# A change to a kernel

A Trainium2 kernel in raw Bass. Each change is traced through the code before it is run; then its result is given, and at the end why.

## The inputs

From the reference program:

~~~python
D_MODEL = 1024
BATCH = 1
SEQ = 512
DEPTH = 1
D_MIX = D_MODEL
DN_WIDTH = D_MIX // 2
DN_HEAD_K = 128
DN_HEAD_V = 128
DN_HEADS = DN_WIDTH // DN_HEAD_V
CONV_WIDTH = 4
CHUNK = 64
DF_WIDTH = D_MIX - DN_WIDTH
DF_HEAD_QK = 64
DF_HEAD_V = 2 * DF_HEAD_QK
DF_HEADS = DF_WIDTH // DF_HEAD_V
Q_BLOCK = 128
EPS = 1e-6
DN_QK = DN_HEADS * DN_HEAD_K
DN_V = DN_HEADS * DN_HEAD_V
DF_QK = DF_HEADS * 2 * DF_HEAD_QK
DF_V = DF_HEADS * DF_HEAD_V
COL_SIZES = (DN_QK, DN_QK, DN_V, DN_V, DN_HEADS, DN_HEADS, DF_QK, DF_QK, DF_V, DF_V)
IN_COLS = sum(COL_SIZES)
COL_OFFSETS = tuple(int(o) for o in np.cumsum(COL_SIZES)[:-1])
N_META = 16
D_FF = 2816
RET_HEADS = 4
RET_DK = 256
RET_DV = 512
RET_CHUNK = 128
ATT_HEADS = 8
ATT_DH = 128
IDX_HEADS = 8
IDX_DH = 64
TOPK_MAX = 256
DSA_QBLOCK = 32
ROPE_THETA = 10000.0
RET_QK = RET_HEADS * RET_DK
RET_V = RET_HEADS * RET_DV
ATT_W = ATT_HEADS * ATT_DH
IDX_Q = IDX_HEADS * IDX_DH
D_IN = sum(IN_SPLITS)
_drawn_inputs = setup_inputs
def setup_inputs(seed=0):
    out = dict(first_inputs(seed))
    for name, value in second_inputs(seed + 1).items():
        if name != "x":
            out[name + "_2"] = value
    return out
def setup_inputs(seed=0):
    import zlib
    import numpy as np
    out = dict(_drawn_inputs(seed))
    spreads = {}
    factors = {'q_gain': 2.765,
     'k_gain': 3.041,
     'lambda_q1': 8.0,
     'lambda_k1': 8.0,
     'lambda_k2': 21.64,
     'df_out_gain': 2.93,
     'ffn1_norm_2': 5.893,
     'mix_norm_2': 4.23,
     'ffn2_norm_2': 7.811,
     'final_norm_2': 8.269,
     'lambda_q2': 3.98}
    for name, (base, spread) in spreads.items():
        noise = np.random.default_rng([zlib.crc32(name.encode()), seed]).standard_normal(out[name].shape)
        drawn = base * np.exp(spread * noise) if base else spread * noise
        out[name] = __import__('jax').numpy.asarray(drawn.astype(out[name].dtype))
    for name, factor in factors.items():
        out[name] = (out[name] * factor).astype(out[name].dtype)
    return out
~~~

## The kernel

This version passes the check below. Parts that the changes do not touch are left out, as marked.

~~~python
from contextlib import ExitStack
import numpy as np
import concourse.bass as bass
from concourse import mybir
F32 = mybir.dt.float32
F32R = mybir.dt.float32r
ALU = mybir.AluOpType
ACT = mybir.ActivationFunctionType
AX = mybir.AxisListType
P = 128
D = 1024
KD = D // P
T = 512
M = 16
TT = M + T
HALF = TT // 2
TQ = slice(M, TT)
NQ = T // P
# ... lines 19 to 36 left out
ATT_H = 8
K_TOP = 128
SLOTS = 4
RING = 4
LO_PIECES = 4
SQUARES_BEFORE_LAST = 1 + KD + 2 * 2 * KD + RET_H * 8
LAST_COLS = [(0, 256), (256, T)]
# ... lines 44 to 46 left out
def results():
    r = []
    add = lambda key, blocks=0: r.append((key, blocks))
# ... lines 50 to 63 left out
        for key in aside_results(point):
# ... lines 65 to 114 left out
        for key, blocks in done_beside(s):
            add(key, blocks)
    for key, blocks in done_beside(IX_STEPS):
        add(key, blocks)
    for j in range(KD):
        add(("ga", j), 1)
    for s in range(ATT_STEPS + 3):
        if s >= 3:
            add(("AV", s - 3))
        if 2 <= s < ATT_STEPS + 2:
            add(("AP", s - 2))
        if s < ATT_STEPS:
            add(("AS", s))
        for key, blocks in filled(s):
            add(key, blocks)
    for j in range(KD):
        add(("ao", j), 1)
    for hd in range(RET_H):
        if hd:
# ... lines 134 to 184 left out
    for count, first, last in STRETCHES:
# ... lines 186 to 203 left out
HO_POINT = {**{n: POINTS * (n + 1) + 2 for n in range(NQ - 1)}, **{4 + j: DF_START + 8 * j + 15 for j in range(3)}}
# ... lines 205 to 210 left out
def norm_at(p, stage):
    return [i for i in range(8) if norm_point(i) + stage == p]
# ... lines 213 to 228 left out
ATT_STEPS = ATT_H * NQ
PAIR_STEPS = 2 * NQ
# ... lines 231 to 240 left out
HEADS_EARLY = ATT_H - 2
def att_step(s):
    pair, r = divmod(s, PAIR_STEPS)
    return pair, r % 2, r // 2
def att_head(s):
    pair, j, _ = att_step(s)
# ... lines 247 to 253 left out
    for key, _ in projection_keys(g):
# ... lines 255 to 272 left out
        cost, places, before = sum(u[3] for u in todo), PAIR_STEPS, 0
# ... lines 274 to 284 left out
ROTATED = [k for k, _ in RESULTS if k[0] in ("ik", "iq", "aq", "ak")]
TURNED = {k: i + 1 for i, k in enumerate(ROTATED)}
PLACE = {}
# ... lines 288 to 335 left out
BLOCK = {}
# ... lines 337 to 339 left out
    BLOCK[_key] = _b
# ... lines 341 to 351 left out
BLOCKS = _b
BLOCKS_PADDED = -(-BLOCKS // RING) * RING
# ... lines 354 to 379 left out
N_KEPT = CONST["causal"][1]
# ... lines 381 to 406 left out
class Own:
    def __init__(self, engine, sem):
        self.engine, self.sem, self.count, self.last = engine, sem, 0, None
    def own(self, ins):
        self.count += 1
        ins.then_inc(self.sem, 1)
        self.last = (self.sem, self.count)
    def sig(self, ins, sem, value):
        ins.then_inc(sem, 1)
        self.last = (sem, value)
    def sync(self):
        self.engine.wait_ge(*self.last)
def build(nc, w_dram, x_dram, meta_dram, const_dram, small_dram, rot_dram, dec_dram, out_dram):
    with ExitStack() as ctx:
        def sb(name, shape, dt=F32, scope=ctx):
            return scope.enter_context(nc.sbuf_tensor(name, shape, dt))
        def sem(name):
            return ctx.enter_context(nc.semaphore(name))
        w_raw = [sb(f"w_raw{i}", [P, 1024]) for i in range(RING)]
        w_hi = [sb(f"w_hi{i}", [P, 1024], F32R) for i in range(RING)]
        w_lo = [sb(f"w_lo{i}", [P, 1024], F32R) for i in range(RING)]
        h = sb("h", [P, KD, TT])
        const = sb("const", [P, N_KEPT])
# ... lines 430 to 433 left out
        xt = [sb(f"xt{i}", [P, TT]) for i in range(2)]
# ... lines 435 to 448 left out
        with ExitStack() as scope:
            fb = lambda name, shape, dt=F32, scope=scope: sb(name, shape, dt, scope)
            qkv = fb("qkv", [P, 12, T])
            dsz = fb("dsz", [P, 4, T])
            dqk = fb("dqk", [P, 8, T])
            dv = fb("dv", [P, NQ, T])
            with ExitStack() as after:
                mixed_hi = fb("mixed_hi", [P, KD, T], F32R, after)
                mixed_lo = fb("mixed_lo", [P, KD, T], F32R, after)
            state0 = fb("state", [P, 4, P])
            work = [fb(f"dn_{name}", [P, 4, P]) for name in DN_WORK[:-2]]
            work += [x[:, 0:T].rearrange("p (h c) -> p h c", h=4) for x in xt]
            Sx = [[fb(f"score{i}{c}", [P, T]) for c in range(2)] for i in range(2)]
            Pm = [Sx[i][0] for i in range(2)]
            PTs = fb("prob_t", [P, T])
            sz = qkv[:, 4:12, 0:2 * P].rearrange("p (a j) t -> p a j t", a=2)
            mx = [fb(f"mx{i}", [P, 2]) for i in range(2)]
            sums_ = [fb(f"sum{i}", [P, 2]) for i in range(2)]
            ab = fb("ab", [P, NQ, 8])
            tA = fb("tA", [P, NQ, 4])
            tB = fb("tB", [P, NQ, 4])
            beta = fb("beta", [P, NQ, 4])
            g = fb("g", [P, NQ, 4])
            g_chunk = fb("g_chunk", [P, 2, NQ, 4])
            nea = fb("nea", [P, 4])
            sm = fb("sm", [P, 4, NQ, 4])
# ... lines 475 to 480 stand in the diff
            f_lo = sb("f_lo", [P, KF, TT], F32R, scope)
        with ExitStack() as mix:
            mb = lambda name, shape, dt=F32, scope=mix: sb(name, shape, dt, scope)
            x2_hi = mb("x2_hi", [P, KD, TT], F32R)
            x2_lo = mb("x2_lo", [P, KD, TT], F32R)
            with ExitStack() as scope:
                aq = [mb("aq0", [P, 2, T], F32, scope)]
# ... lines 488 to 491 left out
            ga = ya[:GATES_KEPT] + [buffer[:, 0:T] for buffer in (*xt, rs[GATE_RS])]
            xm = mb("few_tokens", [P, KD, 48], F32R)
            with ExitStack() as att:
                with ExitStack() as scope:
                    iq = mb("iq", [P, 4, T], F32, scope)
                aq += [mb("aq1", [P, 2, T], F32, att)]
                av += [mb("av1", [P, NQ, 2 * P], F32, att)]
                ak = [mb(f"ak{i}", [P, 2, TT], F32, att) for i in range(2)]
# ... lines 500 to 502 left out
                with ExitStack() as scope:
                    ix_rot = mb("ix_rot", [P, 2, TT], F32, scope)
                    ik = mb("ik", [P, T], F32, scope)
                    iw = mb("iw", [P, NQ, 8], F32, scope)
# ... lines 507 to 540 left out
        s_lo = sem("w_lo_made")
        s_used = sem("w_block_used")
        s_res = sem("result_ready")
# ... lines 544 to 562 left out
        s_da = sem("delta_scalar")
        s_df = sem("diff_vector")
        s_dfp = sem("diff_prob")
        s_dfa = sem("diff_scalar")
        s_rot = sem("rotated_copy")
# ... lines 568 to 573 stand in the diff
        s_afp = sem("att_prob")
        s_afa = sem("att_scalar")
        s_athi = sem("att_hi_made")
        s_avm = sem("meta_values_low")
# ... lines 578 to 596 left out
        rv_lo, rvm = y_lo, const[:, CAUSAL:N_KEPT]
# ... lines 598 to 602 left out
        rs0, squares0 = dsz[:, 0, :], [dqk[:, k, :] for k in range(KD)]
# ... lines 604 to 618 left out
        def wait_result(eng, key):
            kind, value = READY[key]
            eng.wait_ge({"used": s_used, "summed": s_sqd, "result": s_res}[kind], value)
        def evac_at(key):
            bank, n, count = PLACE[key]
            return s_evac[bank, n], count
        def wait_evac(eng, key):
            eng.wait_ge(*evac_at(key))
        def slot(key):
            bank, n, _ = PLACE[key]
            return psum[bank // 2][:, bank % 2 * 512:(bank % 2 + n) * 512]
        DT, qg, AT, N, U, Tm, Ns_a, Ns_b, Z, kdec, kbg, u = work
# ... lines 631 to 638 left out
        def _(sp):
# ... lines 640 to 646 left out
            sp.dma_start(const[:, CAUSAL:N_KEPT], const_dram[:, CAUSAL:N_KEPT]).then_inc(s_small, 16)
            sp.dma_start(const1[:], const_dram[:, N_KEPT:N_CONST]).then_inc(s_small, 16)
            sp.dma_start(h[:, :, 0:M], meta_dram).then_inc(s_small, 16)
            with sp.Fori(1, BLOCKS_PADDED // RING) as i:
                for j in range(RING):
                    sp.wait_ge(s_lo, i * (RING * LO_PIECES) + LO_PIECES * (j + 1 - RING))
                    sp.dma_start(w_raw[j][:], w_dram[i, j]).then_inc(s_raw[j], 16)
            for a, (c0, c1) in enumerate(LAST_COLS):
                for k0, k1 in STORES[a][:1] if a == len(LAST_COLS) - 1 else STORES[a]:
                    sp.wait_ge(s_y, out_made(a, k1))
                    sp.dma_start(out_dram[:, k0:k1, c0:c1], h[:, k0:k1, M + c0:M + c1]).then_inc(s_out, 16)
        @block.scalar
        def _(act):
            A = Own(act, s_a)
            made = {"w": 0, "sq": 0, "rs": 0, "x": 0, "table": None}
            def w_split(upto):
                while made["w"] < min(upto + 1, BLOCKS_PADDED):
                    b = made["w"]
                    act.wait_ge(s_raw[b % RING], 16 * (b // RING + 1))
                    if b >= RING:
                        act.wait_ge(s_used, b - RING + 1)
                    nc.scalar.activation(w_hi[b % RING][:], w_raw[b % RING][:], ACT.Copy).then_inc(s_hi, 1)
                    made["w"] += 1
            def ahead(key, blocks=1):
                w_split(BLOCK[key] + blocks - 1 + RING - 1)
            def squares(srcs):
                for src in srcs:
# ... lines 674 to 677 left out
                    nc.scalar.activation(square[q % 2][:, 0:w], src, ACT.Square).then_inc(s_sq, 1)
# ... lines 679 to 684 left out
            def rsqrt(key, scale, w):
# ... lines 686 to 692 left out
                if w == T:
                    src, dst = slot(key)[:, 0:T], rs0 if key == ("norm", 0) else rs[r % 2][:, 0:T]
                else:
                    src = slot(key)[:].rearrange("p (a c) -> p a c", a=2)[:, :, 0:HALF]
                    dst = rs[r % 2][:].rearrange("p (a c) -> p a c", a=2)
# ... lines 698 to 708 left out
            def copy_out(key, dst, func=ACT.Copy, w=T):
                wait_result(act, key)
                src = slot(key)[:, 0:w] if w != TT else ps_all(key)
                A.sig(nc.scalar.activation(halves(dst) if w == TT else dst, src, func), *evac_at(key))
            def ffn(i, c0):
# ... lines 714 to 718 left out
                def w_next(b, g, per):
                    b += RING - 1
                    act.wait_ge(s_raw[b % RING], g * (16 * per // RING) + 16 * (b // RING + 1))
                    act.wait_ge(s_used, g * per + (b - RING + 1))
                    nc.scalar.activation(w_hi[b % RING][:], w_raw[b % RING][:], ACT.Copy).then_inc(s_hi, 1)
                made["table"] = None
                def pair(g, first):
                    for j in range(2):
                        gk = ("gate", i, first + j)
                        w_next(b0 + 2 * (first + j), g, 4)
# ... lines 729 to 731 left out
                        w_next(b0 + 2 * (first + j) + 1, g, 4)
                        act.wait_ge(s_xt, g * 2 + (m0 + first + j + 1))
                        nc.scalar.activation(f_hi[:, g * 2 + (first + j), c0:TT], xt[j][:, c0:TT], ACT.Copy).then_inc(s_xhi, 1)
                pair(0, 0)
                with act.Fori(0, KF // 2 - 1) as g:
                    pair(g, 2)
                made["x"] += KF
                made["w"] += 2 * KF
                b1 = BLOCK[("down", i, 0)]
                assert made["w"] == b1 + RING - 1
                if i == 1:
                    for j in range(KD + 1):
                        if j < KD:
                            w_split(b1 + 3 * j + RING - 1)
                        if j:
                            wait_evac(act, ("down", i, j - 1))
                            nc.scalar.activation(x_hi[:, j - 1, :], h[:, j - 1, :], ACT.Copy, scale=sml("mix_gain", j - 1)).then_inc(s_uhi, 1)
                        if j < KD:
                            w_split(b1 + 3 * j + 2 + RING - 1)
                else:
                    nc.scalar.preload_act_table_set(LN_EXP)
                    for j in range(KD - 1):
# ... lines 754 to 759 stand in the diff
                    wait_evac(act, ("down", i, 6))
            for i in range(4):
                act.dma_start(h[:, 2 * i:2 * i + 2, TQ], x_dram[:, 2 * i:2 * i + 2]).then_inc(s_x[i], 16)
                if i == 0:
                    act.dma_start(small[:], small_dram).then_inc(s_gain, 16)
            act.dma_start(const[:, 0:CAUSAL], const_dram[:, 0:CAUSAL]).then_inc(s_const, 16)
# ... lines 766 to 768 left out
            for k in range(KD):
                if k % 2 == 0:
                    act.wait_ge(s_x[k // 2], 16)
                nc.scalar.activation(mixed_hi[:, k, :], h[:, k, TQ], ACT.Copy, scale=sml("norm_gain", k)).then_inc(s_uhi, 1)
                if k == 0:
                    act.wait_ge(s_half, 16)
                    nc.scalar.activation(w_hi[0][:, 0:512], w_raw[0][:, 0:512], ACT.Copy).then_inc(s_halfhi, 1)
                elif k == 1:
                    act.wait_ge(s_raw[0], 16)
                    nc.scalar.activation(w_hi[0][:, 512:1024], w_raw[0][:, 512:1024], ACT.Copy).then_inc(s_hi, 1)
                    made["w"] = 1
            for k in range(KD):
                if k in (0, 2):
                    w_split(1 + k // 2)
                nc.scalar.activation(squares0[k], h[:, k, TQ], ACT.Square).then_inc(s_sq, 1)
            made["sq"] = KD
            w_split(RING - 1)
# ... lines 786 to 789 left out
            for j in range(8):
                key = ("qkv", j)
                w_split(BLOCK[key] + RING)
# ... lines 793 to 810 left out
            A.own(nc.scalar.activation(beta[:], ab[:, :, 0:4], ACT.Exp, scale=-1.0))
            A.sync()
            A.own(nc.scalar.activation(tA[:], tA[:], ACT.Ln, bias=1.0))
            A.sig(nc.scalar.activation(nea[:], sml("a_log", 0, 4), ACT.Exp), s_da, 1)
# ... lines 815 to 817 left out
            w_split(BLOCK[ASIDE_DENSE[0]] + RING - 1)
# ... lines 819 to 822 left out
            def dsig(ins):
                da[0] += 1
                A.sig(ins, s_da, da[0])
            point = [FIRST_POINT]
            def aside():
# ... lines 828 to 831 left out
                for key in ASIDE_DENSE:
                    if dense_done(key) == p:
# ... lines 834 to 841 left out
                        src, dst = slot(key)[:, 0:T], (dsz if name == "dz" else dqk)[:, j % 8, :]
                        if name == "z":
                            src, dst = src.rearrange("p (a t) -> p a t", a=2), sz[:, :, j, :]
# ... lines 845 to 856 stand in the diff
                    A.sync()
                    squares([dqk[:, i, :]])
                for i, first in HO_POINT.items():
                    if p == first - 1 and i < 4:
                        A.sync()
                        squares_chunk(i)
                    elif p == first - 1:
# ... lines 864 to 957 left out
            def rotate(key, half, w, heads=None):
                i = rot[0]
                wait_result(act, key)
                if i >= 2:
                    act.wait_ge(s_turned, i - 1)
# ... lines 963 to 975 left out
            for j in range(4):
# ... lines 977 to 979 left out
                if j == 0:
                    act.wait_ge(s_turned, TURNED[("ik",)])
# ... lines 982 to 985 left out
            def projected(key):
# ... lines 987 to 995 left out
                else:
                    act.wait_ge(s_turned, len(ROTATED))
# ... lines 998 to 1047 left out
            act.wait_ge(s_used, BLOCK[("av", ATT_H // 2 - 1, 1)] + 2)
# ... lines 1049 to 1058 left out
            for hd in range(RET_H):
# ... lines 1060 to 1062 left out
                for j in range(1 if hd else 2, 4):
# ... lines 1064 to 1067 left out
                    dst = square[j % 2][:, 0:T] if j < 2 else square[j % 2][:]
# ... lines 1069 to 1102 left out
                w_split(BLOCK[("rg", hd, 3)] + 1 + 3)
# ... lines 1104 to 1122 left out
            for a, (c0, c1) in enumerate(LAST_COLS):
                key = ("norm", 4 + a)
                wait_result(act, key)
                part = rs[0][:, c0:c1]
# ... lines 1127 to 1133 stand in the diff
                act.dma_start(out_dram[:, k0:k1, c0:c1], h[:, k0:k1, M + c0:M + c1]).then_inc(s_out, 16)
            act.wait_ge(s_out, 16 * sum(len(stores) for stores in STORES))
        @block.vector
        def _(dve):
            V = Own(dve, s_v)
            made = {"rs": 0, "x": 0, "acc": 0}
            def split(makers, c0=0, k0=0, hi=x_hi, lo=x_lo, ks=None):
                d0 = c0 if hi is x_hi else 0
                ks = ks or range(k0, k0 + len(makers))
                def low(m, k):
                    dve.wait_ge(s_xhi, m + 1)
                    V.sig(nc.vector.tensor_tensor(lo[:, k, d0:], xt[m % 2][:, c0:TT],
                                                  hi[:, k, d0:].bitcast(F32), ALU.subtract), s_xlo, m + 1)
                for i, maker in enumerate(makers):
# ... lines 1148 to 1150 left out
                    maker(xt[m % 2][:, c0:TT], m)
# ... lines 1152 to 1155 left out
            def model_norm(gain, c0):
                r = made["rs"]
                dve.wait_ge(s_rs, r + 1)
                split([lambda dst, m, k=k: V.sig(nc.vector.scalar_tensor_tensor(
                    dst, h[:, k, c0:TT], sml(gain, k), rs[r % 2][:, 0:TT - c0], ALU.mult, ALU.mult), s_xt, m + 1)
                    for k in range(KD)], c0)
# ... lines 1162 to 1171 stand in the diff
            V.sig(nc.vector.memset(eps[:], EPS), s_eps, 1)
            V.sig(nc.vector.memset(square[0][:, 0:T], 0.0), s_warm, 1)
            dve.wait_ge(s_gain, 16)
            for k in range(KD):
# ... lines 1176 to 1178 left out
                nc.vector.scalar_tensor_tensor(mixed_lo[:, k, :], h[:, k, TQ], sml("norm_gain", k), mixed_hi[:, k, :].bitcast(F32),
# ... lines 1180 to 1187 left out
            def normed(k):
# ... lines 1189 to 1191 left out
                V.sig(nc.vector.scalar_tensor_tensor(xt[m % 2][:, M:TT], h[:, k, TQ], sml("norm_gain", k), rs0, ALU.mult, ALU.mult),
                      s_xt, m + 1)
                made["x"] += 1
            def normed_low(k):
                dve.wait_ge(s_xhi, k + 1)
                V.sig(nc.vector.tensor_tensor(x_lo[:, k, M:TT], xt[k % 2][:, M:TT], x_hi[:, k, M:TT].bitcast(F32), ALU.subtract),
                      s_xlo, k + 1)
            def head_norm(i):
                r = made["rs"]
                dve.wait_ge(s_rs, r + 1)
                if i < 8:
                    t, gain, const_s = qkv[:, i, :], (P ** -0.5 if i < 4 else 1.0), None
                    V.sig(nc.vector.scalar_tensor_tensor(t, t, gain, rs[r % 2][:, 0:T], ALU.mult, ALU.mult), s_rsd, r + 1)
                else:
                    t = dqk[:, i - 8, :]
                    gain = sml("q_gain" if i < 12 else "k_gain")
                    V.sig(nc.vector.scalar_tensor_tensor(t, t, gain, rs[r % 2][:, 0:T], ALU.mult, ALU.mult), s_rsd, r + 1)
                    if i < 12:
                        V.sync()
                        V.own(nc.vector.tensor_scalar(t, t, 64 ** -0.5, None, ALU.mult))
                made["rs"] += 1
# ... lines 1213 to 1218 stand in the diff
                if j == 0:
                    dve.wait_ge(s_rs, 1)
                    dve.sem_inc(s_rsd, 1)
                    made["rs"] += 1
                V.own(nc.vector.tensor_tensor(ps[:, 0:T], ps[:, 0:T], rs0, ALU.mult))
# ... lines 1224 to 1234 left out
                if 3 <= j < 3 + KD:
                    normed(j - 3)
                if 4 <= j:
# ... lines 1238 to 1248 stand in the diff
            V.sync()
            V.own(nc.vector.tensor_scalar(tA[:], g[:], -1.0, None, ALU.mult))
            V.sync()
# ... lines 1252 to 1254 left out
            for i in norms_after(12):
                head_norm(i)
            dve.wait_ge(s_da, 1)
# ... lines 1258 to 1274 left out
            def per_head(name):
                return K(name).unsqueeze(1).broadcast_to([P, 4, P])
            point = [FIRST_POINT]
            def head_scaled(i, dst):
                r = made["rs"]
                dve.wait_ge(s_rs, r + 1)
                V.sig(nc.vector.scalar_tensor_tensor(dst, dqk[:, i - 4, :], sml("df_gain"), rs[r % 2][:, 0:T], ALU.mult, ALU.mult),
# ... lines 1282 to 1285 left out
                dve.wait_ge(s_rs, r + 1)
                o = qkv[:, 0:4, n * P:n * P + P]
                V.sig(nc.vector.scalar_tensor_tensor(o, o, sml("dn_gain"), heads(rs[r % 2][:, 0:T]), ALU.mult, ALU.mult), s_rsd, r + 1)
                made["rs"] += 1
# ... lines 1290 to 1302 stand in the diff
                if s is not None:
                    j, n, i = s // NQ, s % NQ, s % 2
                    w = (n + 1) * P
                    key = ("S", j, n)
# ... lines 1307 to 1342 left out
            for n in range(NQ):
# ... lines 1344 to 1354 left out
                V.own(nc.vector.tensor_scalar(DT[:], DTt[:], 0.0, None, ALU.min))
# ... lines 1356 to 1360 left out
                dve.wait_ge(s_da, 2 + 2 * n + 1)
                V.sync()
                V.own(nc.vector.tensor_tensor(N[:], N[:], DTt[:], ALU.mult))
                V.sync()
                V.own(nc.vector.tensor_tensor(Tm[:], N[:], per_head("join0"), ALU.mult))
                V.sync()
# ... lines 1367 to 1376 stand in the diff
                wait_evac(dve, ("gcb", n))
                dsig(nc.vector.tensor_tensor(qg[:], qkv[:, 0:4, tok], EG[:], ALU.mult), "qg", n)
                aside()
                for l in range(5):
# ... lines 1381 to 1383 left out
                    if l < 4:
                        dsig(nc.vector.tensor_tensor(Ns[(l + 1) % 2][:], N[:], per_head(f"join{l + 2}"), ALU.mult), f"Ns{l + 1}", n)
# ... lines 1386 to 1427 left out
            def head_out(i):
                def maker(dst, m):
                    src = qkv[:, i, :] if i < 4 else dqk[:, i - 4, :] if i in HO_POINT else dst
# ... lines 1431 to 1444 left out
                    if i < 4:
                        src, dst = (x.rearrange("p (a t) -> p a t", a=2) for x in (src, dst))
# ... lines 1447 to 1489 left out
            def ffn(i, c0):
# ... lines 1491 to 1496 left out
                def pair(g, first):
                    for j in range(2):
# ... lines 1499 to 1504 left out
                        dve.wait_ge(s_used, g * 4 + (b0 + 2 * f + 1))
                        nc.vector.tensor_tensor(qq, psg, nn, ALU.mult).then_inc(evac_in(gate, g)[0], 1)
                        dve.wait_ge(s_used, g * 4 + (b0 + 2 * f + 2))
# ... lines 1508 to 1526 left out
                def down(key, j, c, hw):
# ... lines 1528 to 1530 left out
                    src = slot(key)[:, 0:hw]
                    if hw == TT:
                        hh, src = halves(hh), ps_all(key)
# ... lines 1534 to 1557 left out
                def out_part(a, i):
                    k0, k1 = OUT_PARTS[a][i]
                    c0, c1 = LAST_COLS[a]
# ... lines 1561 to 1569 left out
                def last_down(a):
                    c0, c1 = LAST_COLS[a]
# ... lines 1572 to 1589 left out
            def rotated(key, table, dst, w, rows=slice(0, P)):
# ... lines 1591 to 1593 left out
                src = slot(key)[:, 0:T] if w == T else ps_all(key)
# ... lines 1595 to 1727 left out
            for hd in range(RET_H):
# ... lines 1729 to 1794 left out
                def ret_out(d):
                    def maker(dst, m):
# ... lines 1797 to 1799 left out
                        src = ret_y[:, d, :]
# ... lines 1801 to 1830 left out
        def _(pe):
            done = {"sq": 0, "acc": 0}
            def begin(key):
                for last in FREE[key]:
                    wait_evac(pe, last)
                return slot(key)
            def mm(out, lhsT, rhs, start, stop):
                return nc.tensor.matmul(out, lhsT, rhs, start=start, stop=stop)
# ... lines 1839 to 1855 left out
            def total(key, n, w):
# ... lines 1857 to 1861 left out
                else:
                    for a in range(2):
                        m = mm(ps[:, a * 512:a * 512 + HALF], K("ones"), square[1][:, a * HALF:a * HALF + HALF], True, True)
                m.then_inc(s_res, 1)
            def dense(key, parts, x=(x_hi, x_lo), made_before=None, order=range(KD), made=s_xlo, halfway=None):
                ps = begin(key)
                b = BLOCK[key]
                if b >= RING:
                    pe.wait_ge(s_lo, LO_PIECES * (b + 1))
                w = (w_hi[b % RING], w_lo[b % RING])
                for i, k in enumerate(order):
                    if halfway and i == KD // 2:
                        halfway()
                    if made_before is not None:
                        pe.wait_ge(made, made_before + i + 1)
                    if b < RING:
                        pe.wait_ge(s_lo, LO_PIECES * b + k * LO_PIECES // KD + 1)
                    for o0, c0, c1 in parts:
                        m = mm3(ps[:, o0:o0 + c1 - c0], (w[0][:, k * P:k * P + P], w[1][:, k * P:k * P + P]),
                                (x[0][:, k, c0:c1], x[1][:, k, c0:c1]), i == 0, i == KD - 1)
                m.then_inc(s_used, 1)
            SEQ = [(0, M, TT)]
            ALL = [(0, 0, HALF), (512, HALF, TT)]
            pe.wait_ge(s_warm, 1)
            for _ in range(WARMING):
                mm(slot(("norm", 0))[:, 0:T], square[0][:, 0:P], square[0][:, 0:T], True, True)
            unscaled = (mixed_hi, mixed_lo)
            def norm_sum():
                pe.wait_ge(s_const, 16)
                pe.wait_ge(s_acc, 1)
                mm(begin(("norm", 0))[:, 0:T], K("ones"), squares0[0], True, True).then_inc(s_res, 1)
                done["acc"] = 1
            for j in range(12):
                dense(("qkv", j), [(0, 0, T)], unscaled, made_before=0 if j == 0 else None, made=s_ulo,
# ... lines 1896 to 1911 stand in the diff
            ps = begin(("lam",))
            mm(ps[:, 0:2], K("ones")[0:64], lamt[0:64, 0:2], True, True).then_inc(s_res, 1)
            def four(key, f):
                ps = begin(key)
                for hd in range(4):
                    m = f(ps[:, hd * P:hd * P + P], hd)
                m.then_inc(s_res, 1)
            point = [FIRST_POINT]
            def aside():
                p = point[0]
                point[0] += 1
                for key, u in [unit for at, unit in zip(DENSE_POINTS, ASIDE_UNITS) if at == p]:
                    if u == 0:
                        begin(key)
                        if key[0] == "dv":
                            begin(("dv", 0))
                    b = BLOCK[key] + u // 8
                    if u % 8 == 0:
                        pe.wait_ge(s_lo, LO_PIECES * (b + 1))
                    w = (w_hi[b % RING], w_lo[b % RING])
# ... lines 1932 to 1940 left out
                    if u % 8 == 7:
                        m.then_inc(s_used, 1)
                for i in norm_at(p, 1):
# ... lines 1944 to 1950 left out
                if s is not None:
# ... lines 1952 to 1956 left out
                    m.then_inc(s_res, 1)
                e = df_at(p, 2)
                if e is not None:
# ... lines 1960 to 1964 left out
                    m.then_inc(s_res, 1)
                e = df_at(p, 3)
                if e is not None:
# ... lines 1968 to 1972 left out
                    m.then_inc(s_res, 1)
# ... lines 1974 to 1979 left out
            m.then_inc(s_res, 1)
            aside()
            for n in range(NQ):
# ... lines 1983 to 2014 left out
                for c in range(2):
# ... lines 2016 to 2023 left out
                    if c:
# ... lines 2025 to 2031 left out
                        m.then_inc(s_res, 1)
# ... lines 2033 to 2037 left out
            def out_part(j, first, last):
                key, b = ("wo", j), BLOCK[("wo", j)]
                if first == 0:
                    begin(key)
                    pe.wait_ge(s_lo, LO_PIECES * (b + 1))
# ... lines 2043 to 2048 left out
                if last == KD:
                    m.then_inc(s_used, 1)
# ... lines 2051 to 2061 left out
            def ffn(i, parts):
# ... lines 2063 to 2066 left out
                def pair(g, first):
                    for j in range(4):
# ... lines 2069 to 2074 left out
                        pe.wait_ge(s_lo, g * (4 * LO_PIECES) + LO_PIECES * (b + 1))
# ... lines 2076 to 2081 left out
                        m.then_inc(s_used, 1)
# ... lines 2083 to 2089 left out
                def down(j, g, key, parts, used=True, beside=None):
# ... lines 2091 to 2095 left out
                    for q in range(3):
# ... lines 2097 to 2099 left out
                        pe.wait_ge(s_lo, g * (12 * LO_PIECES) + LO_PIECES * (b + 1))
# ... lines 2101 to 2107 left out
                        if used:
                            m.then_inc(s_used, 1)
# ... lines 2110 to 2117 left out
                def part_sum(a, last):
                    c0, c1 = LAST_COLS[a]
# ... lines 2120 to 2122 left out
                    if last:
                        m.then_inc(s_res, 1)
                for a, (c0, c1) in enumerate(LAST_COLS):
# ... lines 2126 to 2132 left out
                    if not final:
                        m.then_inc(s_res, 1)
# ... lines 2135 to 2141 left out
            def wide(keys):
                sl = [begin(k) for k in keys]
                b = BLOCK[keys[-1]]
                for i in range(4):
                    pe.wait_ge(s_lo, LO_PIECES * (b + i + 1))
# ... lines 2147 to 2156 left out
                    m.then_inc(s_used, 1)
# ... lines 2158 to 2166 left out
            def att_out(j, first, last):
                key, b = ("ao", j), BLOCK[("ao", j)]
                if first == 0:
                    begin(key)
                    pe.wait_ge(s_lo, LO_PIECES * (b + 1))
                w = (w_hi[b % RING], w_lo[b % RING])
                for k in range(first, last):
                    wait_evac(pe, ("AV", max(s for s in range(ATT_STEPS) if att_head(s) == k)))
                    m = mm3(slot(key)[:, 0:T], (w[0][:, k * P:k * P + P], w[1][:, k * P:k * P + P]),
                            (att_hi[:, k, :], att_lo[:, k, :]), k == 0, k == KD - 1)
                if last == KD:
                    m.then_inc(s_used, 1)
            def unit(key, n, k, _):
# ... lines 2180 to 2182 left out
                if key[0] != "av":
# ... lines 2184 to 2186 left out
                    if k == 0:
                        begin(key)
                        pe.wait_ge(s_lo, LO_PIECES * (b + 1))
# ... lines 2190 to 2192 left out
                    if k == KD - 1:
                        m.then_inc(s_used, 1)
                    return
                if k == 0 and n % NQ == 0:
                    begin(key)
                b = BLOCK[("av", key[1], 1)] + k // 4
                if n == 0:
                    pe.wait_ge(s_lo, LO_PIECES * (b + 1))
                a = slice(k % 4 * 256, k % 4 * 256 + 256)
                if n == NQ:
                    pe.wait_ge(s_xm, 3)
                    m = few_rows(slot(key)[:, 0:256], k, (w_hi[b % RING][:, a], w_lo[b % RING][:, a]))
                    if k % 4 == 3:
                        m.then_inc(s_used, 1)
# ... lines 2207 to 2209 left out
                m = mm3(out, (x2_hi[:, k, tk], x2_lo[:, k, tk]), (w_hi[b % RING][:, a], w_lo[b % RING][:, a]), k == 0, k == KD - 1)
                if (n, k) == (NQ - 1, KD - 1):
                    m.then_inc(s_res, 1)
# ... lines 2213 to 2215 left out
            for s in range(IX_STEPS):
                n, j = 1 + s // 4, s % 4
                pe.wait_ge(s_turned, TURNED["iq", j])
                ps = begin(("is", n, j))
                for a in range(2):
                    r = slice(64 * a, 64 * a + 64)
                    m = mm(ps[:, a * 512:a * 512 + (n + 1) * P], iq[r, j, n * P:n * P + P], ik[r, 0:(n + 1) * P], True, True)
                m.then_inc(s_res, 1)
                for piece in beside(s):
                    unit(*piece)
            for piece in beside(IX_STEPS):
                unit(*piece)
# ... lines 2228 to 2233 stand in the diff
                    if e % PAIR_STEPS == 0:
                        wait_evac(pe, ("av", pair, 0))
                        wait_evac(pe, ("av", pair, 1))
                    wait_evac(pe, ("AP", e))
                    ps = begin(("AV", e))
                    mm(ps[:, 0:P], avm[pair % 2][:, j * P:j * P + P], At[i][:, 0:P], True, False)
                    for kt in range(n + 1):
                        m = mm(ps[:, 0:P], av[pair % 2][:, kt, j * P:j * P + P], At[i][:, (kt + 1) * P:(kt + 2) * P], False, kt == n)
                    m.then_inc(s_res, 1)
                if 2 <= s < ATT_STEPS + 2:
                    e = s - 2
                    n, i = att_step(e)[2], e % 2
                    pe.wait_ge(s_afp, e + 1)
                    ps = begin(("AP", e))
# ... lines 2248 to 2262 stand in the diff
                if s in (ATT_STEPS, ATT_STEPS + 1):
                    first = HEADS_EARLY // 2 * (s - ATT_STEPS)
                    att_out(OUT_EARLY, first, first + HEADS_EARLY // 2)
            for j in range(KD):
                att_out(j, HEADS_EARLY if j <= OUT_EARLY else 0, KD)
            for hd in range(RET_H):
                if hd:
                    dense(("rq", hd, 1), SEQ, (x2_hi, x2_lo))
                for j in range(2):
                    dense(("rk", hd, j), ALL, (x2_hi, x2_lo))
                wide([("rv", hd, i) for i in range(3)])
                dense(("rg", hd, 0), SEQ, (x2_hi, x2_lo))
                pe.wait_ge(s_rqklo, 4 * hd + 4)
                for kt in range(NQ + 1):
                    ps = begin(("rs", hd, kt))
# ... lines 2278 to 2282 left out
                    m.then_inc(s_res, 1)
                dense(("rg", hd, 1), SEQ, (x2_hi, x2_lo))
# ... lines 2285 to 2288 left out
                for d in range(4):
                    ps = begin(("ry", hd, d))
# ... lines 2291 to 2297 left out
                    m.then_inc(s_res, 1)
# ... lines 2299 to 2302 left out
                for j in range(KD):
# ... lines 2304 to 2306 left out
                    pe.wait_ge(s_lo, LO_PIECES * (b + 1))
# ... lines 2308 to 2312 left out
                    m.then_inc(s_used if j % 2 else s_res, 1)
# ... lines 2314 to 2321 left out
        def _(pool):
            def low(j, p):
                piece = slice(p * 1024 // LO_PIECES, (p + 1) * 1024 // LO_PIECES)
                nc.gpsimd.tensor_tensor(w_lo[j][:, piece], w_raw[j][:, piece], w_hi[j][:, piece].bitcast(F32),
                                        ALU.subtract).then_inc(s_lo, 1)
# ... lines 2327 to 2455 left out
~~~

## The check

Each version is built for the chip and then run in the instruction-level simulator with its race detector on. The run must end, and the outputs must be finite and agree with the reference within bounds. A version can fail by a data race, a semaphore race, a deadlock, NaN or inf, wrong values, a read of memory that it has not written, or a refusal by the build. The simulator fills memory that was never written with NaN and refuses most reads of bytes that still belong to an earlier tile.

## Change 1, to the kernel above

~~~diff
--- before.py
+++ after.py
@@ -475,6 +475,7 @@
             esm = fb("esm", [P, 4, NQ, 4])
             cb = fb("cb", [P, NQ, 4])
             lamt = fb("lamt", [P, 8])
+            gate_parts = fb("gate_parts", [P, KD, 16], F32R)
             const1 = fb("const1", [P, N_CONST - N_KEPT])
         with ExitStack() as scope:
             f_hi = sb("f_hi", [P, KF, TT], F32R, scope)
@@ -568,6 +569,7 @@
         s_turned = sem("queries_keys_rotated")
         s_ixt = sem("indexer_tables")
         s_few = sem("few_rows_read")
+        s_gatew = sem("gate_parts_packed")
         s_ik = sem("indexer_keys_copied")
         s_relud = sem("relu_used")
         s_af = sem("att_vector")
@@ -754,6 +756,7 @@
                         w_split(b1 + 3 * j + 3 + RING - 1)
                         act.wait_ge(s_acc, SQUARES_BEFORE_LAST + 2 * j + 1)
                         nc.scalar.activation(h[:, j, TQ], h[:, j, TQ], ACT.Copy, scale=sml("final_gain", j)).then_inc(s_gained, 1)
+                    w_split(BLOCKS_PADDED - 1)
                 act.wait_ge(s_xhi, made["x"])
                 if i == 1:
                     wait_evac(act, ("down", i, 7))
@@ -845,12 +848,14 @@
                         A.sig(nc.scalar.activation(dst, src, ACT.Copy), *evac_at(key))
                 w_split(BLOCK[ASIDE_DENSE[0]] + aside_blocks(p + 1) + RING - 1)
                 all_squares(p)
+                head_rsqrts(p)
                 exps(p)
             def rsqrts(p):
                 for i in norm_at(p, 2):
                     rsqrt(("hn", 8 + i), 1.0 / 64, T)
+            def head_rsqrts(p):
                 for i, first in HO_POINT.items():
-                    if p == first + 2:
+                    if p == first + 1:
                         rsqrt(("ho", i), 1.0 / P, T)
             def all_squares(p):
                 for i in norm_at(p, -1):
@@ -1127,7 +1132,6 @@
                 A.sig(nc.scalar.activation(part, slot(key)[:, 0:c1 - c0], ACT.Ln, bias=eps[:, 0:1], scale=1.0 / D), *evac_at(key))
                 A.sync()
                 A.sig(nc.scalar.activation(part, part, ACT.Exp, scale=-0.5), s_rs, made["rs"] + a + 1)
-            w_split(BLOCKS_PADDED - 1)
             a, (c0, c1) = len(LAST_COLS) - 1, LAST_COLS[-1]
             for k0, k1 in STORES[a][1:]:
                 act.wait_ge(s_y, out_made(a, k1))
@@ -1162,10 +1166,10 @@
                 V.sync()
                 dve.sem_inc(s_rsd, 1)
                 made["rs"] += 1
-            def few(name, key, scale, dst):
+            def few(name, key, scale, dst, rows=8):
                 wait_result(dve, key)
                 V.sync()
-                V.sig(nc.vector.tensor_tensor(dst[0:8, 0:T], slot(key)[0:8, 0:T], scale[0:8], ALU.mult), s_few, {"ab": 1, "iw": 2}[name])
+                V.sig(nc.vector.tensor_tensor(dst[0:rows, 0:T], slot(key)[0:rows, 0:T], scale[0:rows], ALU.mult), s_few, {"ab": 1, "iw": 2}[name])
                 if name == "ab":
                     V.sync()
                     dve.sem_inc(evac_at(key)[0], 1)
@@ -1213,6 +1217,12 @@
             V.own(nc.vector.tensor_tensor(lamt[0:64, 0:1], sml("lq1")[0:64], sml("lk1")[0:64], ALU.mult))
             V.sig(nc.vector.tensor_tensor(lamt[0:64, 1:2], sml("lq2")[0:64], sml("lk2")[0:64], ALU.mult), s_df, 1)
             for j in range(12):
+                if j == 11:
+                    b = BLOCK[("ab",)]
+                    dve.wait_ge(s_lo, LO_PIECES * (b + 1))
+                    for i, w in enumerate((w_hi, w_lo)):
+                        rows = w[b % RING][:].rearrange("p (k c) -> p k c", k=KD)[:, :, 0:8]
+                        nc.vector.tensor_copy(gate_parts[:, :, 8 * i:8 * i + 8], rows).then_inc(s_gatew, 1)
                 key = ("qkv", j)
                 wait_result(dve, key)
                 ps = slot(key)
@@ -1238,11 +1248,14 @@
                     normed_low(j - 4)
                 for i in norms_after(j):
                     head_norm(i)
-            few("ab", ("ab",), rs0, xt[0])
+            few("ab", ("ab",), rs0, xt[0], 16)
             key = ("ab_t",)
             wait_result(dve, key)
             dve.wait_ge(s_small, 48)
-            V.sig(nc.vector.tensor_copy(ab[:].rearrange("p n c -> p (n c)"), slot(key)[:, 0:NQ * 8]), *evac_at(key))
+            turned = slot(key)[:, 0:NQ * 16].rearrange("p (n c) -> p n c", c=16)
+            V.own(nc.vector.tensor_copy(ab[:], turned[:, :, 0:8]))
+            V.sync()
+            V.sig(nc.vector.tensor_tensor(ab[:], turned[:, :, 8:16], ab[:], ALU.add), *evac_at(key))
             V.sync()
             dtb = sml("dt_bias", 0, 4).unsqueeze(1).broadcast_to([P, NQ, 4])
             V.own(nc.vector.tensor_tensor(g[:], ab[:, :, 4:8], dtb, ALU.add))
@@ -1290,13 +1303,13 @@
             def aside():
                 p = point[0]
                 point[0] += 1
-                for i in norm_at(p, 3):
-                    head_norm(8 + i)
                 for i, first in HO_POINT.items():
                     if p == first + 3 and i < 4:
                         chunk_scaled(i)
                     elif p == first + 3:
                         head_scaled(i, dqk[:, i - 4, :])
+                for i in norm_at(p, 3):
+                    head_norm(8 + i)
                 if p < DF_START or (p - DF_START) % 2 == 0:
                     return
                 s = df_at(p, 0)
@@ -1367,10 +1380,10 @@
                 dsig(nc.vector.scalar_tensor_tensor(Tm[:], Tm[:], -1.0, per_head("ident"), ALU.mult, ALU.add), "T", n)
                 dsig(nc.vector.tensor_tensor(Ns[0][:], N[:], per_head("join1"), ALU.mult), "Ns0", n)
                 aside()
+                dve.wait_ge(s_da, 2 + 2 * n + 2)
+                V.own(nc.vector.tensor_tensor(DT[:], DT[:], per_head("tri"), ALU.mult))
                 wait_result(dve, ("U0", n))
                 V.sig(nc.vector.tensor_copy(U[:].rearrange("p h c -> p (h c)"), slot(("U0", n))[:, 0:T]), *evac_at(("U0", n)))
-                dve.wait_ge(s_da, 2 + 2 * n + 2)
-                V.own(nc.vector.tensor_tensor(DT[:], DT[:], per_head("tri"), ALU.mult))
                 wait_result(dve, ("A0", n))
                 V.sync()
                 V.sig(nc.vector.tensor_tensor(AT[:], heads(slot(("A0", n))[:, 0:T]), DT[:], ALU.mult), *evac_at(("A0", n)))
@@ -1896,16 +1909,21 @@
                       halfway=norm_sum if j == 2 else None)
                 for i in norms_after(j):
                     sums(("hn", i), 1, T)
-            def few_t(name, count, src):
+            def few_t(name, count, src, r=8):
                 pe.wait_ge(s_few, count)
                 ps = begin((name + "_t",))
                 for n in range(NQ):
-                    m = nc.tensor.transpose(ps[:, n * 8:n * 8 + 8], src[0:8, n * P:n * P + P], const[0:8, 0:8])
+                    m = nc.tensor.transpose(ps[:, n * r:n * r + r], src[0:r, n * P:n * P + P], const[0:r, 0:r])
                 m.then_inc(s_res, 1)
-            dense(("ab",), [(0, 0, T)], unscaled)
+            ps = begin(("ab",))
+            pe.wait_ge(s_gatew, 2)
+            for k in range(KD):
+                mm(ps[0:16, 0:T], gate_parts[:, k, :], mixed_hi[:, k, :], k == 0, False)
+                m = mm(ps[0:16, 0:T], gate_parts[:, k, :], mixed_lo[:, k, :], False, k == KD - 1)
+            m.then_inc(s_used, 1)
             for i in norms_after(12):
                 sums(("hn", i), 1, T)
-            few_t("ab", 1, xt[0])
+            few_t("ab", 1, xt[0], 16)
             pe.wait_ge(s_xlo, KD)
             pe.wait_ge(s_small, 48)
             pe.wait_ge(s_df, 1)
@@ -2228,6 +2246,15 @@
             for j in range(KD):
                 dense(("ga", j), SEQ, (x2_hi, x2_lo))
             for s in range(ATT_STEPS + 3):
+                if s < ATT_STEPS:
+                    pair, j, n = att_step(s)
+                    if n == 0:
+                        pe.wait_ge(s_turned, max(TURNED["aq", pair, j], TURNED["ak", pair, j]))
+                    w = M + (n + 1) * P
+                    ps = begin(("AS", s))
+                    for o, c0, c1 in (ALL if w == TT else [(0, 0, w)]):
+                        m = mm(ps[:, o:o + c1 - c0], aq[pair % 2][:, j, n * P:n * P + P], ak[pair % 2][:, j, c0:c1], True, True)
+                    m.then_inc(s_res, 1)
                 if s >= 3:
                     e = s - 3
                     (pair, j, n), i = att_step(e), e % 2
@@ -2248,15 +2275,6 @@
                     nc.tensor.transpose(ps[0:M, 0:P], Ax[i][:, 0:M], K("ident"))
                     for kt in range(n + 1):
                         m = nc.tensor.transpose(ps[:, (kt + 1) * P:(kt + 2) * P], Ax[i][:, M + kt * P:M + kt * P + P], K("ident"))
-                    m.then_inc(s_res, 1)
-                if s < ATT_STEPS:
-                    pair, j, n = att_step(s)
-                    if n == 0:
-                        pe.wait_ge(s_turned, max(TURNED["aq", pair, j], TURNED["ak", pair, j]))
-                    w = M + (n + 1) * P
-                    ps = begin(("AS", s))
-                    for o, c0, c1 in (ALL if w == TT else [(0, 0, w)]):
-                        m = mm(ps[:, o:o + c1 - c0], aq[pair % 2][:, j, n * P:n * P + P], ak[pair % 2][:, j, c0:c1], True, True)
                     m.then_inc(s_res, 1)
                 for piece in FILL.get(s, []):
                     unit(*piece)
~~~

### Trace

1. Hunks in order.
- `gate_parts` is added: `[P, KD, 16]` F32R, 512 bytes per partition.
- `s_gatew` is added.
- `w_split(BLOCKS_PADDED - 1)` moves from the tail into the `else` branch of the scalar `ffn`.
- The `("ho", i)` rsqrt moves from point `first + 2` to the end of the work at `first + 1`.
- `few` gains `rows`.
- The vector engine packs `gate_parts` at `j == 11`.
- `ab` is rebuilt from 16 transposed columns.
- In the vector `aside`, the `ho` scaling comes before `head_norm`.
- The `DT` mask moves before the `U0` copy.
- `few_t` gains `r`, and the `("ab",)` matmuls use `gate_parts`.
- In the PE attention loop, the `("AS", s)` block moves from after `AP` to before `AV`.

2. `gate_parts`: who writes it before the PE reads? The vector engine runs `dve.wait_ge(s_lo, LO_PIECES * (b + 1))`, then two `tensor_copy` instructions, each with `.then_inc(s_gatew, 1)`. For i = 0 columns 0 to 7 come from `w_hi`; for i = 1 columns 8 to 15 come from `w_lo`. All 16 columns are written, and the PE waits for 2. Pool raises `s_lo` after reading `w_hi`, so `w_hi` was also finished. Reuse of that ring place needs `s_used`, which the PE raises on the last `ab` matmul, itself after `s_gatew` 2. The weight bytes are therefore held long enough.

3. The `ab` arithmetic. The product has 16 rows: rows 0-7 are hi weights and 8-15 lo weights, each accumulated over `mixed_hi` and `mixed_lo`. The start flag is true only at the first matmul (`k == 0` with `mixed_hi`), and stop only at the last. `few` scales 16 rows by `rs0[0:16]` into `xt[0][0:16]`. Four transposes by `const[0:16, 0:16]` fill 64 columns. The copy takes columns 0:8, `V.sync()` follows, and the add takes 8:16 from PSUM and `ab` from SBUF, so only one tensor input is in PSUM, which is the limit the Trainium skill's PSUM page gives for VectorE. The result is the sum of both parts, and evacuation is signalled only by the final add.

4. Do the moved `ho` rsqrts still pair with the vector engine? For `first = f`, the scalar engine now does `ho` at the end of point f+1, while a head norm with `norm_point` f has its rsqrt at f+2. The vector engine at f+3 handles `ho` first, then `head_norm`. Both sides have the order ho, hn, so `made["rs"]` agrees. The lines that place the PE's `ho` sum and `rsqrts(p)` are left out; nothing printed contradicts the pairing.

5. The `DT` mask waits for `s_da` `2 + 2 * n + 2` and touches only `DT`. The `AT` product still follows behind `V.sync()`, whose `last` is then the later `U` copy. Completion in order on the vector queue covers the earlier mask: its page calls that queue strict FIFO, yet warns that a semaphore or an intervening instruction is needed between write and read; the `U` copy stands between and is waited for.

6. The earlier `w_split(BLOCKS_PADDED - 1)`: at j = 6 the loop already splits to `b1 + 24`. The extra splits, at most up to the padded end, need `s_used` from the `("down", i, 7)` blocks. How the PE reaches those lies in left-out lines, so no cycle can be shown or excluded here.

7. The attention reorder. `results()` has no hunk. It still lists, per step, `add(("AV", s - 3))`, then `add(("AP", s - 2))`, then `add(("AS", s))`. All three have `blocks=0`, and the PE raises `s_res` by one for each. `wait_result` does `kind, value = READY[key]` and waits on a plain count of `s_res`. Do these counts still name the right instruction? The lines that fill `READY` are left out, but a shared counter with one value per key needs PE order to match the order of the list, and the old PE order AV, AP, AS did match it.

8. First trips, with c the `s_res` count before the step.
- s = 0 and s = 1 issue only `AS`, one increment each in either order. Nothing differs.
- s = 2: the list gives AP 0 = c+1, AS 2 = c+2. The PE now issues AS 2 first, so c+1 arrives with AS 2. It then waits for `s_afp` 1 and starts the AP 0 transposes, whose last one brings c+2.

The consumer of AP 0 waits for c+1. That is met when AS 2 completes, while the AP 0 transposes may be waiting or running. The consumer then reads the AP 0 bank with no order against the PE's writes to it.

9. Could another wait close this? The consumer copies probabilities out of the AP slot and signals `evac_at(("AP", 0))`. The AV matmuls wait on that evacuation, which is downstream. `pe.wait_ge(s_afp, e + 1)` says only that the probabilities in `Ax` are ready; it says nothing about the transposes being complete. AP consumer lines are left out, but `wait_result` is the printed mechanism carrying a PE result counted on `s_res` to a reader, and its value now belongs to AS 2.

10. Middle trip, s = 3, ignoring fills that come after: list AV 0 = c+1, AP 1 = c+2, AS 3 = c+3; PE order AS 3, AV 0, AP 1. The reader of AV 0 passes on AS 3, and the reader of AP 1 passes on AV 0. At s = 34 only AV 31 remains, so the total agrees and later results are correctly numbered. The error stays in steps 2 to 31, where `AS` is issued together with the others.

11. Does it deadlock first? AS 2 is now awaited at c+2, so its reader also needs AP 0. AP 0 depends on step 0's probabilities, made from AS 0, already issued. AS 3 waits likewise on AV 0 and AP 1, which depend on earlier scores. No cycle follows from these. `FREE` for the slots is left out, so slot waits cannot be tabulated. A semaphore race is a poorer name: only the PE raises `s_res`, and its increments come in order; each value is definite but names the wrong result.

12. Weighing: the gate path and the delta changes close on printed lines. The attention move leaves `results()` in the old order, so from step 2 a reader of AP 0 is released by AS 2 and meets the PE's transposes in the same PSUM bank. The Trainium skill's PSUM page states that such a bank shared by TensorE writes and another engine is a collision without arbitration. The race detector should report this unordered PSUM access before any output comparison. The residual doubt is the unseen `READY` construction.

Verdict before the run: it fails with a data race (chance of passing: 5 in 100).

### Result

The version failed with a data race.

~~~text
PsumBankConflict: PSUM bank conflict (core 0): Activation READ(slot3) and the earlier PE WRITE(slot3) both use PSUM bank 6, partitions 0-31, and nothing orders them: the earlier instruction is PE instruction #5413 and engine Activation is only synchronized with PE instructions through #5411.
Prior Instruction I-8943 :  PE Matmult out=[dt.float32@slot3_set+128:[[1024, 128], [1, 128]]] in=[dt.float32@const_set:[[768, 128], [1, 128]], dt.float32@att_score0_set+16:[[528, 128], [1, 128]]] start_tensor_calc=True stop_tensor_calc=True is_transpose=True tile_size=(128, 128) tile_position=(0, 0)  update:S[result_ready]++1
Current Instruction I-1163 : ACT Activation wait:S[result_ready]>=177 out=[dt.float32@att_prob_t0_set:[[640, 16], [1, 128]]] in=[dt.float32@slot3_set:[[1024, 16], [1, 128]], 0, 1, 0] func=ActivationFunctionType.Copy  update:S[scalar_order]++1
~~~

## Trying a fix

Steps 7 and 8 found this fault. Prior instruction #5413 is AP 0's last transpose into `slot3`; the current Activation's `result_ready>=177` orders it only through #5411, which fits AS 2's single matmul. `results()` must list `AS` before `AV` and `AP`, preserving the intended PE order.

~~~diff
--- before.py
+++ after.py
@@ -120,10 +120,10 @@
         add(("ga", j), 1)
     for s in range(ATT_STEPS + 3):
+        if s < ATT_STEPS:
+            add(("AS", s))
         if s >= 3:
             add(("AV", s - 3))
         if 2 <= s < ATT_STEPS + 2:
             add(("AP", s - 2))
-        if s < ATT_STEPS:
-            add(("AS", s))
         for key, blocks in filled(s):
             add(key, blocks)
~~~

The list then matches the PE's AS, AV, AP order, so each reader should wait for its own increment of `s_res`. Totals and weight blocks stay the same. The left-out slot placement likely follows this list, so `AS` may get another slot and wait on a different evacuation, which could bring a deadlock. The earlier `w_split(BLOCKS_PADDED - 1)` also remains untested by the run. These risks are real but smaller than the repaired mismatch. Chance of passing: 79 in 100.

The patched version passed the check.

The run confirms that with `AS` listed first no race or deadlock shows in the simulator; the patched version was not run on a chip. The patch cures the fault and gives up nothing of the change: the PE still issues `AS` first. The forecast's slot placement rested on left-out lines and brought no failure. The gate, `ho`, `DT` and `w_split` hunks passed only together, so none is proven alone. No other printed place needs mending.

## Why change 1 failed

The rule is that a wait on a counter shared by several results names a result only while the list that numbers them has the order in which they are issued. Before the change `results()` and the PE loop agreed on AV, AP, AS, and that agreement alone protected the reader of AP 0. The PSUM page of the Trainium skill adds that two engines on one bank and quadrant at once collide without arbitration. On a chip the reader of AP 0 could meet a collision or copy stale data (not run).

The trace in hindsight. The trace's forecast was right. Steps 7 and 8 decided it: the unchanged list order against the moved `AS` block. The recounts hold: steps 2 to 31 misnumbered, s = 34 left with AV 31 alone, `b1 + 24` at j = 6.

Two slips, without weight. Step 5 credits the strict FIFO queue to the vector engine's own page, but other pages state it; that page has only the warning. Steps 1 and 4 put the `ho` rsqrt at "the end of the work" or "the end of point f+1", but `exps(p)` follows `head_rsqrts(p)`.

Step 7 rested on the unprinted filling of `READY`, which the result and the repair support. Doubts left in step 4 (`ho` pairing) and step 6 (early `w_split`) are settled for the simulator, since the patched version keeps those lines and passes.

To carry over. When a block that raises a shared counting semaphore is moved among other blocks raising it, check that no result's count can now be reached before that result's own increment. Number, in both orders, one step in which all of those blocks run; reordering the table the same way keeps every count exact.
